# A change to a kernel

A Trainium2 kernel in Tile for eight cores. Each change is traced through the code before it is run; then its result is given, and at the end why.

## The inputs

From the reference program:

~~~python
D_MODEL = 1024
BATCH = 1
SEQ = 512
DEPTH = 1
CHUNK = 64
CONV_W = D_MODEL
CONV_A_K = 3
LRU_W = D_MODEL
LRU_HEADS = 8
LRU_BW = LRU_W // LRU_HEADS
CONV_B_K = 4
LRU_C = 8.0
D_FF = 4 * D_MODEL
N_MOD = 6
N_IN = 3 * CONV_W + 2 * LRU_W + 2 * D_MODEL
EPS = 1e-6
SPLITS = (CONV_W, 2 * CONV_W, 3 * CONV_W, 3 * CONV_W + LRU_W,
          3 * CONV_W + 2 * LRU_W, 3 * CONV_W + 2 * LRU_W + D_MODEL)
kernel_name = "hybrid_shortconv_rglru_sandwich_adaln"
_drawn_inputs = setup_float32
def setup_float32(seed: int = 0) -> dict:
    key = jax.random.key(0)
    ks = jax.random.split(key, 24)
    L, D = DEPTH, D_MODEL
    f32 = jnp.float32
    def nrm(k, shape, scale):
        return jax.random.normal(k, shape, f32) * scale
    u = jax.random.uniform(ks[15], (L, LRU_W), f32, 0.9, 0.999)
    return {
        "x": nrm(ks[0], (BATCH, SEQ, D), 1.0),
        "c": nrm(ks[1], (BATCH, D), 1.0),
        "w_mod": nrm(ks[2], (L, D, N_MOD * D), 0.5 * D ** -0.5),
        "b_mod": nrm(ks[3], (L, N_MOD * D), 0.02),
        "g_pre_mix": 1.0 + nrm(ks[4], (L, D), 0.02),
        "g_post_mix": 1.0 + nrm(ks[5], (L, D), 0.02),
        "w_in": nrm(ks[6], (L, D, N_IN), D ** -0.5),
        "conv_a_w": nrm(ks[7], (L, CONV_A_K, CONV_W), CONV_A_K ** -0.5),
        "conv_a_b": nrm(ks[8], (L, CONV_W), 0.02),
        "w_a_out": nrm(ks[9], (L, CONV_W, D), CONV_W ** -0.5),
        "conv_b_w": nrm(ks[10], (L, CONV_B_K, LRU_W), CONV_B_K ** -0.5),
        "conv_b_b": nrm(ks[11], (L, LRU_W), 0.02),
        "w_gate_r": nrm(ks[12], (L, LRU_HEADS, LRU_BW, LRU_BW), LRU_BW ** -0.5),
        "b_gate_r": nrm(ks[13], (L, LRU_W), 0.02),
        "w_gate_i": nrm(ks[14], (L, LRU_HEADS, LRU_BW, LRU_BW), LRU_BW ** -0.5),
        "b_gate_i": nrm(ks[16], (L, LRU_W), 0.02),
        "lru_lambda": jnp.log(u) - jnp.log1p(-u),
        "w_b_out": nrm(ks[17], (L, LRU_W, D), LRU_W ** -0.5),
        "w_o": nrm(ks[18], (L, D, D), D ** -0.5),
        "g_pre_mlp": 1.0 + nrm(ks[19], (L, D), 0.02),
        "g_post_mlp": 1.0 + nrm(ks[20], (L, D), 0.02),
        "w_mlp_up": nrm(ks[21], (L, D, D_FF), D ** -0.5),
        "w_mlp_down": nrm(ks[22], (L, D_FF, D), D_FF ** -0.5),
    }
def setup_float32(seed=0):
    import zlib
    import numpy as np
    out = dict(_drawn_inputs(seed))
    spreads = {}
    factors = {'g_pre_mix': 5.911,
     'g_post_mix': 8.0,
     'conv_a_b': 64.0,
     'conv_b_b': 64.0,
     'b_gate_r': 200.0,
     'b_gate_i': 200.0,
     'g_pre_mlp': 28.139,
     'g_post_mlp': 104.964}
    for name, (base, spread) in spreads.items():
        noise = np.random.default_rng([zlib.crc32(name.encode()), seed]).standard_normal(out[name].shape)
        drawn = base * np.exp(spread * noise) if base else spread * noise
        out[name] = __import__('jax').numpy.asarray(drawn.astype(out[name].dtype))
    for name, factor in factors.items():
        out[name] = (out[name] * factor).astype(out[name].dtype)
    return out
def setup_inputs():
    return {k: jnp.asarray(v).astype(jnp.bfloat16) for k, v in setup_float32(0).items()}
~~~

## The kernel

This version passes the check below.

~~~python
from concourse import mybir
import concourse.bass as bass
from concourse.masks import make_identity
AX = ("core_a", "core_b", "hbm")
ACT = mybir.ActivationFunctionType
ALU = mybir.AluOpType
GROUPS = [list(range(8))]
def input_shard_spec():
    last2 = (None, AX)
    return {
        "c": (None, AX),
        "w_mod": (None, AX, None),
        "conv_a_w": (None, None, AX),
        "conv_a_b": last2,
        "conv_b_w": (None, None, AX),
        "conv_b_b": last2,
        "w_gate_r": (None, AX, None, None),
        "b_gate_r": last2,
        "w_gate_i": (None, AX, None, None),
        "b_gate_i": last2,
        "lru_lambda": last2,
        "w_a_out": (None, None, AX),
        "w_b_out": (None, None, AX),
        "w_mlp_up": (None, None, AX),
        "w_mlp_down": (None, AX, None),
    }
def kernel(tc, ins, outs):
    nc = tc.nc
    bf = mybir.dt.bfloat16
    f32 = mybir.dt.float32
    P = 128
    D = 1024
    S = 512
    K = 8
    T = 64
    EPS = 1e-6
    with tc.sbuf_pool(name="sb", bufs=1) as sb, tc.psum_pool(name="ps", bufs=8) as ps:
        def st(shape, dt, name, tag=None):
            return sb.tile(shape, dt, name=name, tag=tag or name)
        def bank(name, shape=None, dt=f32):
            return ps.tile(shape or [P, S], dt, name=name, tag="bank")
        held = {
            "modA": ("ya0", "ya1", "yb0", "yb1", "modB", "m0", "m1", "modC", "h20", "h21"),
            "m1": ("modD",),
            "h21": ("dn00", "dn01", "dn1a0", "dn1a1", "dn1b0", "dn1b1", "out0", "out1a", "out1b"),
        }
        def exchange(name, dst, src, sems=1, behind=None, **kw):
            with tc.collective(replica_groups=GROUPS, shared_outs=[dst], sems=sems, stream=name) as cc:
                r = cc.sems[0]
                inc = cc.remote_dma_broadcast_einops(dst, src, remote_sem=r, **kw)
                trigger = [one for one in nc.cur_bb.bb.instructions if "Trigger" in type(one).__name__][-1]
                cc.wait_inc(r, inc, acquire=[dst])
            if behind is not None:
                tc.add_manual_dep(trigger, behind.name,
                                  mybir.DependencyInfo(mybir.DependencyClass.NoSync, mybir.DependencyReason.SCHED_ONLY),
                                  reason="the later chunk's partial sums first")
            for other in held.pop(name, ()):
                tc.hold_ready_signals(GROUPS, trigger, stream=other)
            return trigger
        def after(load, producer):
            tc.add_manual_dep(load if isinstance(load, mybir.Instruction) else load.ins, producer.ins.name,
                              mybir.DependencyInfo(mybir.DependencyClass.Sync, mybir.DependencyReason.DATA),
                              reason="load paced behind an exchange")
        with tc.manual_schedule(engines={mybir.EngineType.PE}):
            def order(later, earlier, reason):
                tc.add_manual_dep(later.ins, earlier.ins.name,
                                  mybir.DependencyInfo(mybir.DependencyClass.NoSync, mybir.DependencyReason.SCHED_ONLY),
                                  reason=reason)
            table = {"load": None, "since": []}
            def act_tables(name):
                load = nc.scalar.preload_act_table_set(name)
                for one in table["since"]:
                    order(load, one, "table set still in use")
                table["load"], table["since"] = load, []
            def act(*args, **kw):
                one = nc.scalar.activation(*args, **kw)
                order(one, table["load"], "table set")
                table["since"].append(one)
                return one
            last_load = [None]
            def load(out, in_, gate=None):
                one = nc.sync.dma_start(out=out, in_=in_)
                if last_load[0] is not None:
                    order(one, last_load[0], "load order")
                last_load[0] = one
                if gate is not None:
                    after(one, gate)
                return one
            LNEXP, GELUTANH = "natural_log_exp_and_others", "gelu_apprx_tanh_and_others"
            xt = st([P, 4, D], bf, "xt", "gath")
            def load_x(i):
                load(xt[:, i, :], ins["x"][0][i * P:(i + 1) * P, :])
            act_tables(LNEXP)
            load_x(0)
            cT = st([P, 1], bf, "cT")
            with tc.high_priority():
                nc.gpsimd.dma_start(out=cT[:], in_=ins["c"][0].rearrange("(p j) -> p j", j=1))
            wma = st([P, 2048], bf, "wma")
            load(wma[:], ins["w_mod"][0][:, 0:2048])
            for i in range(1, 4):
                load_x(i)
            pid = nc.sync.partition_id()
            ident = st([P, P], bf, "ident")
            with tc.high_priority():
                make_identity(nc, ident[:])
            w_in = ins["w_in"][0].rearrange("(k p) (s c) -> p k s c", p=P, s=7)
            seg_w = {}
            def load_seg(s, gate=None):
                w = st([P, K, P], bf, f"win{s}")
                seg_w[s] = w
                return load(w[:], w_in[:, :, s, bass.ds(pid * P, P)], gate)
            BA, CA, VA, XB, GB, UA, UB = range(7)
            class Rows:
                def __init__(self, name, items, gate=None):
                    self.tile = st([P, P], bf, name)
                    self.pos = {}
                    self.name = name
                    pos = 0
                    nc.vector.memset(self.tile[:], 0.0)
                    for item, n, eng in items:
                        src = ins[item][0]
                        src = src if len(src.shape) == 2 else src.rearrange("(t q) -> t q", q=P)
                        row = (load if eng is nc.sync else eng.dma_start)(self.tile[pos:pos + n, :], src)
                        if gate is not None:
                            after(row, gate)
                        self.pos[item] = pos
                        pos += n
                def columns(self):
                    pv = bank(self.name + "_ps", [P, P], bf)
                    nc.tensor.transpose(pv[:], self.tile[:], ident[:])
                    self.cols = st([P, P], f32, self.name + "_cols")
                    self.copied = nc.vector.tensor_copy(self.cols[:], pv[:])
                def __call__(self, item, i=0, n=1):
                    o = self.pos[item] + i
                    return self.cols[:, o:o + n]
            ra = Rows("ra", [("b_mod", 48, nc.scalar), ("g_pre_mix", 8, nc.scalar)])
            ones = st([P, P], bf, "ones")
            nc.vector.memset(ones[:], 1.0)
            epst = st([P, 1], f32, "epst")
            nc.vector.memset(epst[:], EPS)
            tiny = st([P, 1], f32, "tiny")
            nc.vector.memset(tiny[:], 1e-18)
            xb = st([P, S + 3], bf, "xb")
            nc.vector.memset(xb[:, 0:3], 0.0)
            cva = st([P, S + 2], bf, "cva")
            nc.vector.memset(cva[:, 0:2], 0.0)
            filler = st([P, S], bf, "filler")
            nc.vector.memset(filler[:], 0.5)
            C = T // 2
            count = {"0": C, "x": C, "1a": C // 2, "1b": C // 2}
            spread = {one: st([P, 4 * (8 * n + 1)], bf, f"spread{one}") for one, n in count.items()}
            def spots(one, lo, hi):
                n = 8 * count[one]
                w = spread[one][:].rearrange("p (q z) -> p q z", z=n + 1)[:, lo:hi, 0:n]
                return w.rearrange("p q (a t w) -> p q a t w", a=2, w=4)[:, :, :, :, 0]
            ce = st([P, 1], f32, "ce")
            act(ce[:], cT[:], ACT.Exp, scale=-1.0)
            cd = st([P, 1], f32, "cd")
            nc.vector.tensor_scalar_add(cd[:], ce[:], 1.0)
            nc.vector.reciprocal(cd[:], cd[:])
            cact = st([P, 1], bf, "cact")
            nc.vector.tensor_mul(cact[:], cd[:], cT[:])
            mod = st([P, 48], f32, "mod")
            def mod_part(w, n, name):
                pm = bank(name + "_ps", [P, n])
                for t in range(n):
                    nc.tensor.matmul(pm[:, t:t + 1], w[:, t * P:(t + 1) * P], cact[:], start=True, stop=True)
                mine = st([P, n], f32, name + "_mine")
                sent = nc.vector.tensor_copy(mine[:], pm[:])
                got = st([P, 8, n], f32, name + "_got")
                trigger = exchange(name, got[:], mine[:], sems=16 if name == "modA" else 1, repeat="R p f -> S p R f")
                return got, sent, trigger
            def mod_sum(got, lo, n):
                first = nc.vector.tensor_reduce(mod[:, lo:lo + n], got[:].rearrange("p r f -> p f r"), axis=mybir.AxisListType.X, op=ALU.add)
                nc.vector.tensor_add(mod[:, lo:lo + n], mod[:, lo:lo + n], ra("b_mod", lo, n))
                return first
            scratch = bank("scratch")
            def warm(n):
                for _ in range(n):
                    nc.tensor.matmul(scratch[:], filler[:, 0:P], filler[:], start=True, stop=True)
            xn = st([P, 4, D], bf, "xn")
            ssx = st([P, 4, 2], f32, "ssx")
            rsx = st([P, 4], f32, "rsx")
            junk = st([P, D], bf, "junk")
            junk2 = st([P, D], bf, "junk2")
            pxT = [bank(f"pxT{j}", [P, 2, S], bf) for j in range(4)]
            done = {}
            def x_tile(i):
                F = 512
                ttr = nc.vector.tensor_tensor_reduce(out=junk2[:, F:], in0=xt[:, i, F:], in1=xt[:, i, F:], scale=1.0 / D, scalar=EPS, op0=ALU.mult,
                                               op1=ALU.add, accum_out=ssx[:, i, 1:2])
                if i == 1:
                    order(ttr, modA_sent, "modulation first")
                    order(ttr, ra.copied, "modulation first")
                sq = act(junk[:, 0:F], xt[:, i, 0:F], ACT.Square, accum_out=ssx[:, i, 0:1])
                if i >= 2:
                    order(sq, done[i - 1][0], "one tile after another")
                if i == 2:
                    order(sq, done[i - 1][1], "one tile after another")
                if i == 3:
                    order(ttr, done[1][2], "one tile after another")
                ln = act(rsx[:, i:i + 1], ssx[:, i, 0:1], ACT.Ln, bias=ssx[:, i, 1:2], scale=1.0 / D)
                ex = act(rsx[:, i:i + 1], rsx[:, i:i + 1], ACT.Exp, scale=-0.5)
                norm = nc.vector.tensor_scalar(xn[:, i, :], xt[:, i, :], rsx[:, i:i + 1], None, op0=ALU.mult)
                done[i] = (ln, ex, norm)
                for k in range(K):
                    nc.tensor.transpose(pxT[k // 2][:, k % 2, i * P:(i + 1) * P], xn[:, i, k * P:(k + 1) * P], ident[:])
                return norm
            ra.columns()
            load_seg(XB)
            rb = Rows("rb", [("conv_b_w", 4, nc.sync), ("conv_b_b", 1, nc.sync), ("lru_lambda", 1, nc.sync),
                             ("b_gate_r", 1, nc.sync), ("b_gate_i", 1, nc.sync)])
            with tc.high_priority():
                gotA, modA_sent, _ = mod_part(wma, 16, "modA")
            wgr = st([P, P], bf, "wgr")
            wgi = st([P, P], bf, "wgi")
            load_seg(GB, modA_sent)
            load(wgr[:], ins["w_gate_r"][0, 0])
            load(wgi[:], ins["w_gate_i"][0, 0])
            va_load = load_seg(CA)
            for s in (VA, BA, UA, UB):
                load_seg(s)
            xs = st([T, D], bf, "xs")
            for h in range(2):
                load(xs[h * C:(h + 1) * C, :], ins["x"][0][bass.ds(pid * C + h * 256, C), :])
            wao = st([P, K, P], bf, "wao")
            load(wao[:], ins["w_a_out"][0].rearrange("(p k) c -> p k c", k=K))
            wbo = st([P, K, P], bf, "wbo")
            load(wbo[:], ins["w_b_out"][0].rearrange("(p k) c -> p k c", k=K))
            wo = st([P, K, D], bf, "wo")
            wup = st([P, K, 512], bf, "wup")
            wo_src = ins["w_o"][0].rearrange("(k p) c -> p k c", p=P)
            def load_wo(lo, hi, gate=None):
                load(wo[:, lo:hi], wo_src[:, lo:hi], gate)
            wmod_part = {}
            def load_mod(name, lo, n, gate=None):
                w = st([P, n * P], bf, name)
                load(w[:], ins["w_mod"][0][:, lo * P:(lo + n) * P], gate)
                wmod_part[name] = w
            load_mod("wmB", 16, 8)
            load_wo(0, 2)
            x_tile(0)
            rc = Rows("rc", [("conv_a_w", 3, nc.gpsimd), ("conv_a_b", 1, nc.gpsimd), ("g_post_mix", 8, nc.gpsimd),
                             ("g_pre_mlp", 8, nc.gpsimd), ("g_post_mlp", 8, nc.gpsimd)], modA_sent)
            warm(5)
            for one in spread.values():
                nc.gpsimd.memset(one[:], 0.0)
            x_tile(1)
            with tc.high_priority():
                mod_sum(gotA, 0, 16)
                g1 = st([P, K], f32, "g1")
                g1_done = nc.vector.scalar_tensor_tensor(g1[:], mod[:, 8:16], 1.0, ra("g_pre_mix", 0, 8), op0=ALU.add, op1=ALU.mult)
            vx = x_tile(2)
            after(va_load, vx)
            hT = st([P, K, S], bf, "hT")
            def make_h():
                last = None
                for k in range(K):
                    src = pxT[k // 2][:, k % 2, :]
                    if k in (2, 3, 6):
                        act(hT[:, k, :], src, ACT.Identity, bias=mod[:, k:k + 1], scale=g1[:, k:k + 1])
                    else:
                        last = nc.vector.tensor_scalar(hT[:, k, :], src, g1[:, k:k + 1], mod[:, k:k + 1], op0=ALU.mult, op1=ALU.add)
                return last
            x_tile(3)
            rb.columns()
            order(rb.copied, make_h(), "input first")
            KS = (0, 2, 1, 3, 4, 5, 6, 7)
            def proj(s, p=None, ks=KS):
                p = p or bank(f"proj{s}")
                for k in ks:
                    nc.tensor.matmul(p[:], seg_w[s][:, k, :], hT[:, k, :], start=k == KS[0], stop=k == KS[-1])
                return p
            H = S // 2
            HALF = [slice(h * H, (h + 1) * H) for h in range(2)]
            pxb = [bank(f"pxb{h}", [P, H]) for h in range(2)]
            for k in KS:
                for h, c in enumerate(HALF):
                    nc.tensor.matmul(pxb[h][:], seg_w[XB][:, k, :], hT[:, k, c], start=k == KS[0], stop=k == KS[-1])
            diag_b = st([P, 4, P], bf, "diag_b")
            for t in range(4):
                nc.vector.tensor_scalar_mul(diag_b[:, t, :], ident[:], rb("conv_b_w", t))
            for h in range(2):
                nc.vector.tensor_copy(xb[:, 3 + h * H:3 + (h + 1) * H], pxb[h][:])
            lab = st([P, 1], f32, "lab")
            act(lab[:], rb("lru_lambda"), ACT.Abs)
            act(lab[:], lab[:], ACT.Exp, scale=-1.0)
            act(lab[:], lab[:], ACT.Ln, bias=1.0)
            lmx = st([P, 1], f32, "lmx")
            nc.gpsimd.tensor_scalar(lmx[:], rb("lru_lambda"), -1.0, 0.0, op0=ALU.mult, op1=ALU.max)
            csn = st([P, 1], f32, "csn")
            nc.gpsimd.tensor_add(csn[:], lab[:], lmx[:])
            nc.gpsimd.tensor_scalar_mul(csn[:], csn[:], -2.0)
            bgh = st([P, 2], f32, "bgh")
            nc.gpsimd.tensor_scalar_mul(bgh[:], rb("b_gate_r", 0, 2), 0.5)
            act_tables(GELUTANH)
            pgb = proj(GB, ks=KS[0:3])
            xc = st([P, S], bf, "xc")
            for h, c in enumerate(HALF):
                pcb = bank(f"pcb{h}", [P, H])
                for t in range(4):
                    nc.tensor.matmul(pcb[:], diag_b[:, t, :], xb[:, c.start + t:c.stop + t], start=t == 0, stop=t == 3)
                if h:
                    nc.vector.tensor_scalar(xc[:, c], pcb[:], rb("conv_b_b"), None, op0=ALU.add)
                else:
                    act(xc[:, c], pcb[:], ACT.Identity, bias=rb("conv_b_b"))
            proj(GB, pgb, KS[3:5])
            pgr = bank("pgr")
            nc.tensor.matmul(pgr[:], wgr[:], xc[:], start=True, stop=True)
            pgi = bank("pgi")
            nc.tensor.matmul(pgi[:], wgi[:], xc[:], start=True, stop=True)
            proj(GB, pgb, KS[5:8])
            tr = st([P, S], f32, "tr")
            act(tr[:], pgr[:], ACT.Tanh, bias=bgh[:, 0:1], scale=0.5)
            tn = st([P, S], f32, "tn")
            act(tn[:], tr[:], ACT.Tanh, bias=csn[:], scale=csn[:])
            ti = st([P, S], bf, "ti")
            act(ti[:], pgi[:], ACT.Tanh, bias=bgh[:, 1:2], scale=0.5)
            gg = st([P, S], bf, "gg")
            act(gg[:], pgb[:], ACT.Gelu_apprx_tanh)
            act_tables(LNEXP)
            ix = st([P, S], bf, "ix")
            ix_done = nc.vector.scalar_tensor_tensor(ix[:], ti[:], 1.0, xc[:], op0=ALU.add, op1=ALU.mult)
            a = st([P, S], f32, "a")
            csn2 = st([P, 1], f32, "csn2")
            nc.gpsimd.tensor_scalar_mul(csn2[:], csn[:], 2.0)
            lm = st([P, S], f32, "lm")
            mul = st([P, S], bf, "mul")
            for c in HALF:
                log_t = act(lm[:, c], tn[:, c], ACT.Ln, scale=-0.25, bias=tiny[:])
                if c.start:
                    order(log_t, mul_done, "halves in turn")
                one = act(a[:, c], tr[:, c], ACT.Exp, scale=csn2[:], bias=csn2[:])
                order(one, log_t, "logarithm first")
                mul_done = act(mul[:, c], lm[:, c], ACT.Exp, scale=0.5)
                order(mul_done, one, "decay first")
            act_tables(GELUTANH)
            bb = st([P, S], bf, "bb")
            hs = st([P, S], f32, "hs")
            yb = st([P, S], bf, "yb")
            def branch_b(h):
                c = HALF[h]
                one = nc.vector.scalar_tensor_tensor(bb[:, c], a[:, c], 1.0, ix[:, c], op0=ALU.add, op1=ALU.mult)
                if h:
                    order(one, cva_done, "halves in turn")
                nc.vector.tensor_mul(bb[:, c], mul[:, c], bb[:, c])
                one = nc.vector.tensor_tensor_scan(hs[:, c], a[:, c], bb[:, c], 0.0 if h == 0 else hs[:, H - 1:H], op0=ALU.mult, op1=ALU.add)
                if h:
                    order(one, ya0_done, "halves in turn")
                return nc.vector.tensor_mul(yb[:, c], hs[:, c], gg[:, c])
            ya = st([P, S], bf, "ya")
            def share(name, y, h, behind=None, late=None):
                t = st([P, K, H], bf, f"{name}_all{h}")
                trigger = exchange(f"{name}{h}", t[:], y[:, HALF[h]], behind=behind, repeat="R (q k) f -> S (R q) k f", sizes={"k": K})
                if late is not None:
                    after(trigger, late)
                return t
            pca = proj(CA)
            ca = st([P, S], bf, "ca")
            order(nc.vector.tensor_copy(ca[:], pca[:]), ix_done, "scan first")
            rc.columns()
            diag = st([P, 3, P], bf, "diag")
            for t in range(3):
                nc.gpsimd.tensor_scalar_mul(diag[:, t, :], ident[:], rc("conv_a_w", t))
            pva = proj(VA)
            yb0_done = branch_b(0)
            yb_all = [share("yb", yb, 0)]
            cva_done = nc.vector.tensor_mul(cva[:, 2:], pva[:], ca[:])
            order(cva_done, yb0_done, "scan first")
            pba = proj(BA)
            ba = st([P, S], bf, "ba")
            for c in HALF:
                act(ba[:, c], pba[:, c], ACT.Copy)
            ya_all = []
            for h, c in enumerate(HALF):
                pcv = bank(f"pcv{h}", [P, H])
                for t in range(3):
                    nc.tensor.matmul(pcv[:], diag[:, t, :], cva[:, c.start + t:c.stop + t], start=t == 0, stop=t == 2)
                ya_done = nc.vector.scalar_tensor_tensor(ya[:, c], pcv[:], rc("conv_a_b"), ba[:, c], op0=ALU.add, op1=ALU.mult)
                if h == 0:
                    ya0_done = ya_done
                    ya_all.append(share("ya", ya, 0))
                    branch_b(1)
            def proj_half(s, h):
                p = bank(f"proj{s}{h}", [P, H])
                for k in range(K):
                    nc.tensor.matmul(p[:], seg_w[s][:, k, :], hT[:, k, HALF[h]], start=k == 0, stop=k == K - 1)
                return p
            def mix_b(h, su):
                pb = bank(f"pb{h}", [P, H])
                for k in range(K):
                    nc.tensor.matmul(pb[:], wbo[:, k, :], yb_all[h][:, k, :], start=k == 0, stop=k == K - 1)
                mb = st([P, H], bf, f"mb{h}")
                return mb, nc.vector.tensor_mul(mb[:], pb[:], su[:])
            def mix_a_mm(h, pa, ks):
                for k in ks:
                    one = nc.tensor.matmul(pa[:], wao[:, k, :], ya_all[h][:, k, :], start=k == 0, stop=k == K - 1)
                return one
            ma_done = []
            def mix_a(h, pa, su, mb):
                ma = st([P, H], bf, f"ma{h}")
                ma_done.append(nc.vector.tensor_mul(ma[:], pa[:], su[:]))
                if h == 1:
                    order(ma_done[1], h2_done, "first chunk first")
                mm = st([P, 8, C], bf, f"mm{h}")
                done = nc.vector.tensor_add(mm[:].rearrange("p s t -> p (s t)"), ma[:], mb[:])
                t = st([P, 8, C], bf, f"m_in{h}")
                sent = exchange(f"m{h}", t[:], mm[:], rearrange="R p S t -> S p R t")
                return t, done, sent
            def over_k(a):
                return a.unsqueeze(1).to_broadcast([P, K, C])
            def over_t(a):
                return a.unsqueeze(2).to_broadcast([P, K, C])
            m_in = [None, None]
            load_wo(2, 4)
            load_wo(4, 6, ya0_done)
            load_wo(6, 8)
            gated = [None]
            def gate(s, h):
                pu = proj_half(s, h)
                tu = st([P, H], bf, f"tu{s}{h}")
                act(tu[:], pu[:], ACT.Tanh, scale=0.5)
                su = st([P, H], bf, f"su{s}{h}")
                gated[0] = nc.vector.tensor_scalar(su[:], tu[:], 0.5, 0.5, op0=ALU.mult, op1=ALU.add)
                return su
            sua0 = gate(UA, 0)
            sub0 = gate(UB, 0)
            mb0, mb0_done = mix_b(0, sub0)
            pa0 = bank("pa0", [P, H])
            mix_a_mm(0, pa0, range(K))
            m_in[0], m0_done, m0_trigger = mix_a(0, pa0, sua0, mb0)
            load_mod("wmC", 24, 16, ma_done[0])
            gotB, modB_sent, _ = mod_part(wmod_part["wmB"], 8, "modB")
            order(modB_sent, m0_done, "mixer first")
            sua1 = gate(UA, 1)
            def load_up(i, gate=None):
                load(wup[:, 2 * i:2 * i + 2], ins["w_mlp_up"][0].rearrange("(k p) c -> p k c", p=P)[:, 2 * i:2 * i + 2], gate)
            load_up(0, m0_done)
            load_up(1)
            sub1 = gate(UB, 1)
            ya_all.append(share("ya", ya, 1, m0_trigger, gated[0]))
            act_tables(LNEXP)
            order(mod_sum(gotB, 16, 8), m0_done, "mixer first")
            ggm = st([P, K], f32, "ggm")
            nc.vector.tensor_mul(ggm[:], mod[:, 16:24], rc("g_post_mix", 0, 8))
            ggm_b = st([P, K, C], bf, "ggm_b")
            nc.vector.tensor_copy(ggm_b[:], over_t(ggm[:]))
            def out_proj(py, h, ks):
                for k in ks:
                    for d in range(K):
                        nc.tensor.matmul(py[:, d, :], wo[:, k, d * P:(d + 1) * P], m_in[h][:, k, :], start=k == 0 and d == 0, stop=k == K - 1 and d == K - 1)
            def sum_sq(sq, name):
                pss = bank(name + "_ss", [P, C])
                for k in range(K):
                    nc.tensor.matmul(pss[:], ones[:], sq[:, k, :], start=k == 0, stop=k == K - 1)
                return pss
            def rstd(pss, name):
                ln = st([P, C], f32, name + "_ln")
                act(ln[:], pss[:], ACT.Ln, bias=epst[:], scale=1.0 / D)
                rs = st([P, C], bf, name + "_rs")
                act(rs[:], ln[:], ACT.Exp, scale=-0.5)
                return rs
            def norm_a(h, py):
                sq2 = st([P, K, C], bf, f"sq2{h}")
                act(sq2[:], py[:], ACT.Square)
                yg = st([P, K, C], bf, f"yg{h}")
                nc.vector.tensor_mul(yg[:], py[:], ggm_b[:])
                return sq2, yg
            def norm_b(h, pss, yg):
                rs2 = rstd(pss, f"n2{h}")
                t2 = st([P, K, C], bf, f"t2{h}")
                nc.vector.tensor_mul(t2[:], yg[:], over_k(rs2[:]))
                x1 = st([P, K, C], bf, f"x1{h}")
                nc.vector.tensor_add(x1[:], t2[:], xT[:, h])
                sq3 = st([P, K, C], bf, f"sq3{h}")
                act(sq3[:], x1[:], ACT.Square)
                return x1, sq3
            def norm_c(h, pss, x1):
                xg = st([P, K, C], bf, f"xg{h}")
                scaled = nc.vector.tensor_mul(xg[:], x1[:], over_t(g2[:]) if h == 0 else g2_b[:])
                rs3 = rstd(pss, f"n3{h}")
                t3 = st([P, K, C], bf, f"t3{h}")
                nc.vector.tensor_mul(t3[:], xg[:], over_k(rs3[:]))
                h2 = st([P, K, C], bf, f"h2{h}")
                if h == 0:
                    order(nc.vector.tensor_copy(sh_b[:], over_t(mod[:, 24:32])), scaled, "scale first")
                done = nc.vector.tensor_add(h2[:], t3[:], sh_b[:])
                t = st([P, 8, K, C], bf, f"h2_all{h}")
                exchange(f"h2{h}", t[:], h2[:], repeat="R p k t -> S p R k t")
                return t, done
            py = [bank(f"py{h}", [P, K, C]) for h in range(2)]
            out_proj(py[0], 0, range(8))
            with tc.high_priority():
                sq2_0, yg_0 = norm_a(0, py[0])
            pxo = bank("pxo", [P, K, T], bf)
            for k in range(K):
                nc.tensor.transpose(pxo[:, k, :], xs[:, k * P:(k + 1) * P], ident[0:T, 0:T])
            xT = st([P, 2, K, C], bf, "xT")
            turned = nc.vector.tensor_copy(xT[:].rearrange("p h k t -> p k h t"), pxo[:].rearrange("p k (h t) -> p k h t", h=2))
            order(turned, m0_done, "mixer first")
            warm(1)
            ss2_0 = sum_sq(sq2_0, "n20")
            gotC, modC_sent, modC_trigger = mod_part(wmod_part["wmC"], 16, "modC")
            yb_all.append(share("yb", yb, 1, modC_trigger))
            load_up(2, modC_sent)
            load_up(3)
            warm(4)
            with tc.high_priority():
                x1_0, sq3_0 = norm_b(0, ss2_0, yg_0)
            mod_sum(gotC, 24, 16)
            g2 = st([P, K], f32, "g2")
            nc.vector.scalar_tensor_tensor(g2[:], mod[:, 32:40], 1.0, rc("g_pre_mlp", 0, 8), op0=ALU.add, op1=ALU.mult)
            sh_b = st([P, K, C], bf, "sh_b")
            g2_b = st([P, K, C], bf, "g2_b")
            ss3_0 = sum_sq(sq3_0, "n30")
            with tc.high_priority():
                h2_0, h2_done = norm_c(0, ss3_0, x1_0)
            order(nc.vector.tensor_copy(g2_b[:], over_t(g2[:])), h2_done, "first chunk first")
            pa1 = bank("pa1", [P, H])
            mix_a_mm(1, pa1, range(K))
            mb1, _ = mix_b(1, sub1)
            m_in[1], m1_done, _ = mix_a(1, pa1, sua1, mb1)
            h2_all = [h2_0]
            load_mod("wmD", 40, 8, m1_done)
            wdn = st([P, 4, D], bf, "wdn", "gath")
            for i in range(2):
                load(wdn[:, 2 * i:2 * i + 2], ins["w_mlp_down"][0].rearrange("(k p) c -> p k c", p=P)[:, 2 * i:2 * i + 2])
            N = 8 * C
            hid = [st([P, 4, N], bf, f"hid{c}") for c in range(2)]
            hid_done = {}
            def up(c, f, p=None, ks=range(K)):
                p = p or bank(f"pup{c}{f}", [P, N])
                for k in ks:
                    nc.tensor.matmul(p[:], wup[:, k, f * P:(f + 1) * P], h2_all[c][:, :, k, :], start=k == 0, stop=k == K - 1)
                if ks[-1] < K - 1:
                    return p
                r = st([P, N], f32, f"rl{f}")
                act(r[:], p[:], ACT.Relu)
                hid_done[c] = nc.vector.tensor_mul(hid[c][:, f, :], r[:], p[:])
            def tokens(t, one):
                if one == "0":
                    return t
                n = count[one]
                lo = n if one == "1b" else 0
                return t.rearrange("p (s t) -> p s t", t=C)[:, :, lo:lo + n]
            spans = {"0": ((0, 4), (4, 8)), "1a": ((0, 4), (4, 8)), "1b": ((0, 6), (6, 8))}
            part, parts, sq4, x1t = {}, {}, {}, {}
            for one in ("0", "1a", "1b"):
                n = count[one]
                sizes = [hi - lo for lo, hi in spans[one]]
                part[one] = [st([P, 8, size, n], bf, f"part{one}{j}") for j, size in enumerate(sizes)]
                parts[one] = [st([P, 8, size, n], bf, f"parts{one}{j}") for j, size in enumerate(sizes)]
                sq4[one] = st([P, K, n, 4], bf, f"sq4{one}")
            def down(one, d, size, eng, p=None, fs=range(4)):
                n = count[one]
                c = int(one[0])
                p = p or bank(f"pdn{one}{d}", [P, size, 8 * n])
                for f in fs:
                    for e in range(size):
                        nc.tensor.matmul(p[:, e, :], wdn[:, f, (d + e) * P:(d + e + 1) * P], tokens(hid[c][:, f, :], one), start=f == 0 and e == 0, stop=f == 3 and e == size - 1)
                if fs[-1] < 3:
                    return p
                src = p[:].rearrange("p e (s t) -> p s e t", t=n)
                j = int(d >= spans[one][1][0])
                lo = d - spans[one][j][0]
                dst = part[one][j][:, :, lo:lo + size, :]
                if eng is nc.vector:
                    return nc.vector.tensor_copy(dst, src)
                return act(dst, src, ACT.Copy)
            def send(one, j):
                return exchange(f"dn{one}{j}", parts[one][j][:], part[one][j][:], rearrange="R p S k t -> S p R k t")
            def tail_reduce(one, j, behind=None):
                n = count[one]
                lo, hi = spans[one][j]
                if one == "0":
                    s4 = st([P, 4, 4, n], f32, "s4", "hT")
                    add = nc.vector.tensor_add(s4[:], parts[one][j][:, 0:4], parts[one][j][:, 4:8])
                    if behind is not None:
                        order(add, behind, "second chunk first")
                    nc.vector.tensor_add(s4[:, 0:2], s4[:, 0:2], s4[:, 2:4])
                    py2 = st([P, 4, n], f32, f"py2{j}")
                    nc.vector.tensor_add(py2[:], s4[:, 0], s4[:, 1])
                else:
                    py2 = bank(f"py2{one}{j}", [P, hi - lo, n])
                    for r in range(8):
                        nc.tensor.matmul(py2[:].rearrange("p k t -> p (k t)"), ident[:], parts[one][j][:, r].rearrange("p k t -> p (k t)"), start=r == 0, stop=r == 7)
                act(sq4[one][:, lo:hi], py2[:].unsqueeze(3).to_broadcast([P, hi - lo, n, 4]), ACT.Square)
                scale = ggf[:, lo:hi].rearrange("p (q a) -> p q a", a=2).unsqueeze(3).to_broadcast([P, (hi - lo) // 2, 2, n])
                return nc.vector.tensor_mul(spots(one, lo // 2, hi // 2), py2[:].rearrange("p (q a) t -> p q a t", a=2), scale)
            def turn_x1(c, x1):
                p = bank(f"x1t_ps{c}", [P, 2, P])
                nc.gpsimd.tensor_copy(spots("x", 0, 4), x1[:].rearrange("p (q a) t -> p q a t", a=2))
                for k in range(K):
                    nc.tensor.matmul(p[:, k % 2, :], spread["x"][:, k * P:(k + 1) * P], ident[:], start=k == 0, stop=k == K - 1)
                x1t[c] = st([P, 256], bf, f"x1t{c}")
                return nc.vector.tensor_copy(x1t[c][:], p[:].rearrange("p a b -> p (a b)"))
            def rows(one):
                m = 4 * count[one]
                lo = m if one == "1b" else 0
                return slice(lo, lo + m)
            def tail_out(one):
                m = 4 * count[one]
                r = rows(one)
                pss = bank(f"ss4{one}", [P, 1])
                for k in range(K):
                    nc.tensor.matmul(pss[r], sq4[one][:, k].rearrange("p t w -> p (t w)"), ones[:, 0:1], start=k == 0, stop=k == K - 1, tile_position=(0, r.start))
                po = bank(f"po{one}", [P, 2, P])
                for k in range(K):
                    nc.tensor.matmul(po[r, k % 2, :], spread[one][:, k * m:(k + 1) * m], ident[:], start=k == 0, stop=k == K - 1, tile_position=(0, r.start))
                ln = st([P, 1], f32, f"ln4{one}")
                act(ln[r], pss[r], ACT.Ln, bias=epst[r], scale=1.0 / D)
                rs = st([P, 1], f32, f"rs4{one}")
                act(rs[r], ln[r], ACT.Exp, scale=-0.5)
                of = st([P, 256], bf, f"of{one}")
                done = nc.vector.scalar_tensor_tensor(of[r], po[r].rearrange("p a b -> p (a b)"), rs[r], x1t[int(one[0])][r], op0=ALU.mult, op1=ALU.add)
                return of, done
            def store(one, o_all):
                n = count[one]
                ov = outs[0][0].rearrange("(c r h t) (q e) -> c h (t q) r e", c=2, h=C // n, t=n, q=4)
                return nc.sync.dma_start(out=ov[int(one[0]), int(one == "1b")], in_=o_all[rows(one)])
            def tail_send(one, of, behind=None):
                o_all = st([P, 8, 256], bf, f"o_all{one}")
                r = rows(one)
                trigger = exchange(f"out{one}", o_all[r], of[r], behind=behind, repeat="R p f -> S p R f")
                return trigger, o_all
            V, A = nc.vector, nc.scalar
            turn_x1(0, x1_0)
            warm(4)
            up(0, 0)
            out_proj(py[1], 1, range(8))
            sq2_1, yg_1 = norm_a(1, py[1])
            half = up(0, 1, None, range(4))
            ss2_1 = sum_sq(sq2_1, "n21")
            x1_1, sq3_1 = norm_b(1, ss2_1, yg_1)
            up(0, 1, half, range(4, K))
            up(0, 2)
            half = up(0, 3, None, range(4))
            ss3_1 = sum_sq(sq3_1, "n31")
            h2_all.append(norm_c(1, ss3_1, x1_1)[0])
            up(0, 3, half, range(4, K))
            p0 = down("0", 0, 2, A, None, range(3))
            p2 = down("0", 2, 2, V, None, range(3))
            down("0", 0, 2, A, p0, range(3, 4))
            down("0", 2, 2, V, p2, range(3, 4))
            send("0", 0)
            gotD, _, _ = mod_part(wmod_part["wmD"], 8, "modD")
            mod_sum(gotD, 40, 8)
            ggf = st([P, K], f32, "ggf")
            nc.vector.tensor_mul(ggf[:], mod[:, 40:48], rc("g_post_mlp", 0, 8))
            down("0", 4, 2, A)
            down("0", 6, 2, V)
            send("0", 1)
            up(1, 0)
            up(1, 1)
            tail_reduce("0", 0)
            up(1, 2)
            up(1, 3)
            spread0 = tail_reduce("0", 1, hid_done[1])
            order(turn_x1(1, x1_1), spread0, "first chunk first")
            down("1a", 0, 4, A)
            send("1a", 0)
            down("1a", 4, 4, V)
            send("1a", 1)
            of0, _ = tail_out("0")
            _, o0 = tail_send("0", of0)
            down("1b", 0, 4, A)
            down("1b", 4, 2, V)
            send("1b", 0)
            last = down("1b", 6, 2, A)
            sent = send("1b", 1)
            after(store("0", o0), last)
            tail_reduce("1a", 0)
            tail_reduce("1a", 1)
            of1, _ = tail_out("1a")
            _, o1 = tail_send("1a", of1, sent)
            tail_reduce("1b", 0)
            tail_reduce("1b", 1)
            of2, last = tail_out("1b")
            _, o2 = tail_send("1b", of2)
            after(store("1a", o1), last)
            store("1b", o2)
~~~

## The check

Each version is built for the chip and then run in the instruction-level simulator with its race detector on. The run must end, and the outputs must be finite and agree with the reference within bounds. A version can fail by a data race, a semaphore race, a deadlock, NaN or inf, wrong values, a read of memory that it has not written, or a refusal by the build. The simulator fills memory that was never written with NaN and refuses most reads of bytes that still belong to an earlier tile. Tile gives a tile its slot at its first write; tiles of one tag take their slots in the order in which the code first writes them, while other ready work may be reordered; a deadlock over slots is found when the kernel is built.

## Change 1, to the kernel above

~~~diff
--- before.py
+++ after.py
@@ -1,5 +1,6 @@
 from concourse import mybir
 import concourse.bass as bass
+from concourse.libnrt import PhysicalAddress, get_dma_mask_from_physical, logical_to_physical_core_id
 from concourse.masks import make_identity
 AX = ("core_a", "core_b", "hbm")
 ACT = mybir.ActivationFunctionType
@@ -57,6 +58,18 @@
             for other in held.pop(name, ()):
                 tc.hold_ready_signals(GROUPS, trigger, stream=other)
             return trigger
+        def gather(name, dst, src):
+            with tc.collective(replica_groups=GROUPS, shared_outs=[dst], sems=1, stream=name) as cc:
+                r = cc.sems[0]
+                for arm in tc.SwitchCoreId([mybir.EngineType.Pool]):
+                    rank = arm.logical % 8
+                    base = arm.logical - rank
+                    cores = [logical_to_physical_core_id(base + q, arm.node_id_4) for q in range(8)]
+                    masks = [get_dma_mask_from_physical(q, cores[0]) for q in cores]
+                    root = PhysicalAddress.from_phys(cores[0], node_id=arm.node_id_4)
+                    cc.remote_dma(dst[:, rank, :], src, remote_sem=r, pid=root.pnc, routing_id=root.rid, dma_engine_mask=masks[rank])
+                    if rank == 0:
+                        cc.wait_inc(r, sum(bin(m).count("1") for m in masks), acquire=[dst])
         def after(load, producer):
             tc.add_manual_dep(load if isinstance(load, mybir.Instruction) else load.ins, producer.ins.name,
                               mybir.DependencyInfo(mybir.DependencyClass.Sync, mybir.DependencyReason.DATA),
@@ -621,6 +634,9 @@
             def tail_send(one, of, behind=None):
                 o_all = st([P, 8, 256], bf, f"o_all{one}")
                 r = rows(one)
+                if one == "0":
+                    gather("out0", o_all[r], of[r])
+                    return None, o_all
                 trigger = exchange(f"out{one}", o_all[r], of[r], behind=behind, repeat="R p f -> S p R f")
                 return trigger, o_all
             V, A = nc.vector, nc.scalar
~~~

### Trace

1. The diff, hunk by hunk.
 - Hunk 1 imports `PhysicalAddress`, `get_dma_mask_from_physical` and `logical_to_physical_core_id`; no buffer is touched.
 - Hunk 2 adds `gather(name, dst, src)`: one collective with one semaphore, a per-core switch on the Pool engine, one `cc.remote_dma` per arm into `dst[:, rank, :]`, and a `cc.wait_inc` under `if rank == 0`.
 - Hunk 3 sends chunk "0" through `gather("out0", o_all[r], of[r])` instead of `exchange`, and returns `None, o_all`. It touches tile `o_all0`, tile `of0` and the stream "out0".

2. Names and return values. `gather` calls `tc.collective`, `cc.sems[0]` and `cc.wait_inc` as `exchange` does. The new `None` lands in `_, o0 = tail_send("0", of0)`, where it is discarded. The later `tail_send("1a", of1, sent)` takes `sent` from `sent = send("1b", 1)`, so no use of the missing trigger remains.

3. Shapes. `count["0"]` is 32, so `rows("0")` has m = 4*32 = 128 and lo = 0: the slice is 0:128. `o_all0` is [128, 8, 256] bf16, 4096 bytes a partition. `dst[:, rank, :]` is [128, 256], and `of[r]` is [128, 256]. Rank 0 covers row group 0, rank 3 group 3, rank 7 group 7, so the eight senders write disjoint 512-byte runs per partition. Both sides are SBUF, reachable by DMA. No new tile is created, so space does not grow.

4. Who receives? In the old path the line was `exchange(f"out{one}", o_all[r], of[r], behind=behind, repeat="R p f -> S p R f")`, which goes through `remote_dma_broadcast_einops`: each of the eight cores receives all eight groups. In the new path, arms with logical 0, 3 and 7 compute base = 0, and `root = PhysicalAddress.from_phys(cores[0], ...)` is core 0 in all three. `pid=root.pnc, routing_id=root.rid` is therefore the destination of every arm. Core 0's `o_all0` gets groups 0 to 7. On cores 1 to 7 nothing is sent into `o_all0`, not even the core's own group, because a core's own 512 bytes also go to the root.

5. Semaphore count on the root. Does the wait match the increments? Sender q uses `dma_engine_mask=masks[rank]`, and the root waits for `sum(bin(m).count("1") for m in masks)`, one per engine named over all eight senders. The Trainium skill's DMA page says each participating engine posts its own strongly ordered +1 after its data, and that only the full count means that everything landed. A sum over all masks is the full count under that scheme. The contents of the masks, and what `cc.remote_dma` posts for them, are not printed, so no shortfall can be shown. The increments come from one collective with its own stream, and no other wait uses this semaphore in the printed lines.

6. Could the wait on the root deadlock? The root's Pool waits for eight sends. Each send needs `of0`, which needs `tail_out("0")`, which needs both `tail_reduce("0", 0)` and `tail_reduce("0", 1)`, which need `send("0", 0)` and `send("0", 1)`. Those stand before the gather in the code on all cores. The later `send("1b", 0)` is not an input of any `of0`. Cores 1 to 7 only send and go on, so no cycle shows.

7. Ready signals. Does the held list still name a live stream? `held["h21"]` contains "out0", and the `exchange("h21", ...)` call runs `tc.hold_ready_signals(GROUPS, trigger, stream=other)` before the gather is traced. The collective is still opened with `stream=name` equal to "out0", so the hold still has a stream to apply to. How the ready signals of a root-only write are formed is not printed.

8. The trigger lookup in later exchanges. `nc.cur_bb.bb.instructions` is scanned for the last "Trigger", and a switch may leave a different current block. Each later `exchange` issues its own broadcast just before the scan, so the last Trigger in that block is its own. Nothing in the lookup depends on a block before the switch.

9. Who reads `o_all0`? The only reader is `after(store("0", o0), last)`, which runs `nc.sync.dma_start(out=ov[...], in_=o_all[rows(one)])`. That call has no rank test; it stands outside `gather` and runs on all eight cores. On core 0 the source holds eight written groups, and the acquire in its arm orders the read.

10. The same store on core 3. The rank-3 arm contains only the send; `if rank == 0` skips the wait. The store then copies 128 partitions × 4096 bytes from `o_all0`. `st` without a `tag` argument uses the name as the tag, here "o_all0", so no other tile lived in that slot and no memset fills it. Its bytes were never written on core 3, and the simulator holds NaN there. The extra dependency on `last = down("1b", 6, 2, A)` delays the read and supplies no data.

11. Where the NaN goes. `ov[0, 0]` selects c = 0 and h = 0 with t = 32. The token index runs over r = 0..7 and t = 0..31, so the store covers tokens 0 to 255 of 512, all 1024 columns. On cores 1 to 7 that half of `outs[0]` becomes NaN. The stores for "1a" and "1b" still use the broadcast and write tokens 256 to 511 only, so nothing repairs the first half. A DMA copy does no arithmetic that would stop earlier; the NaN travels straight to the output.

12. Does the check see those cores? `input_shard_spec` shards some inputs, and no output shard spec is printed. The passing code broadcasts the whole result to every core and has every core store all of it, as for an output replicated over the eight cores. If only core 0's copy were compared, the finite requirement could still hold there; the comparison code is not printed.

13. Weighing. The root path of steps 3, 5 and 6 looks sound on the printed lines, with the mask count as its unseen part. The fault of steps 9 to 11 is certain on every schedule: seven cores store a tile that none of their lines or peers writes. The cause is a read of unwritten memory; since the reader is a plain DMA into the output, it is expected to surface as NaN in the output. The main room for a pass is a comparison limited to core 0.

Verdict before the run: it produces NaN or inf (chance of passing: 19 in 100).

### Result

The version read memory that it had not written, or went out of bounds.

~~~text
concourse.bass_interp.WorkerFailure: Worker process crashed during simulation: 2 (exit code 1), 3 (exit code 1), 4 (exit code 1), 5 (exit code 1), 6 (exit code 1), 7 (exit code 1), 8 (exit code 1)
Worker 2 raised RuntimeError: Attempt to read data for sbuf tensor o_all0_1227 (id: 172) accessed memory that's uninitialized
(The other workers' errors are in this exception's `raised`, and on stderr.)
~~~

## Why change 1 failed

Another version passed the same check. Against the failing version:

~~~diff
--- before.py
+++ after.py
@@ -632,7 +632,7 @@
                 ov = outs[0][0].rearrange("(c r h t) (q e) -> c h (t q) r e", c=2, h=C // n, t=n, q=4)
                 return nc.sync.dma_start(out=ov[int(one[0]), int(one == "1b")], in_=o_all[rows(one)])
             def tail_send(one, of, behind=None):
-                o_all = st([P, 8, 256], bf, f"o_all{one}")
+                o_all = st([P, 8, 256], bf, f"o_all{one}") if one != "0" else o_all0
                 r = rows(one)
                 if one == "0":
                     gather("out0", o_all[r], of[r])
@@ -640,6 +640,8 @@
                 trigger = exchange(f"out{one}", o_all[r], of[r], behind=behind, repeat="R p f -> S p R f")
                 return trigger, o_all
             V, A = nc.vector, nc.scalar
+            o_all0 = st([P, 8, 256], bf, "o_all0")
+            nc.gpsimd.memset(o_all0[:], 0.0)
             turn_x1(0, x1_0)
             warm(4)
             up(0, 0)
~~~

The cause is a store that every core still runs, although the gather fills only one core's tile.

In `gather`, every arm sends to `root = PhysicalAddress.from_phys(cores[0], ...)`. All eight groups, each core's own included, therefore land in core 0's `o_all0`. The old `exchange` with `repeat="R p f -> S p R f"` pushed every group to all eight cores. `store("0", o0)` has no rank test. On the other seven cores its DMA reads 128 partitions by 4096 bytes that neither a local line nor a peer has written. The message names `o_all0_1227` in worker 2 as uninitialized, and workers 2 to 8 crashed; worker 1, likely core 0, is not listed. The deciding rule is the stated check, as the message shows it: a plain DMA's read of a never-written SBUF tile is refused.

The repair creates `o_all0` early, runs `nc.gpsimd.memset(o_all0[:], 0.0)` on every core, and makes `tail_send` use that tile. It only silences the check: seven cores now store zeros for tokens 0 to 255. That this passes suggests those copies are not compared; no printed line shows it.

On the chip, by the code, those seven cores would store leftover SBUF bytes. Whether anyone uses their copies is not printed, so harm to the result is unclear (not run).

The trace in hindsight. The cause was right; the way it was expected to surface was not. Steps 9 and 10 decided it.

Step 11, "the NaN travels straight to the output", and step 13, "expected to surface as NaN in the output", are false: the simulator refused the DMA's read, so nothing reached the output.

Step 6, "The root's Pool waits for eight sends", is false: `cc.wait_inc` here only declares a count, for which core 0's later accesses to `o_all0` wait; the call itself holds no engine.

Step 5's mask sum stands in the passing version, so the simulator accepts it. Steps 7 and 8 rested partly on unprinted behaviour; the pass settles them for the simulator. Step 12's doubt about comparison could not rescue a refused read; the passing zeros make a narrower comparison likely.

To carry over. When a broadcast to all cores becomes a send to one root, list every later reader of the destination that all cores still run, and find who writes those bytes on the cores that are not the root.
